# A change to a kernel

A Trainium2 kernel in raw Bass. Each change is traced through the code before it is run; then its result is given, and at the end why.

## The inputs

From the reference program:

~~~python
D_MODEL = 1024
BATCH = 1
SEQ = 2048
DEPTH = 1
DEC_BATCH = 1
DEC_SEQ = 32
PAST_LEN = 256
CHUNK = 64
D_CONV = D_MODEL // 2
D_LRU = D_MODEL - D_CONV
N_LRU_HEADS = 8
LRU_HEAD_DIM = D_LRU // N_LRU_HEADS
CONV_A_WIDTH = 3
CONV_B_WIDTH = 4
LRU_C = 8.0
N_GROUPS = 4
EXPERTS_PER_GROUP = 4
N_EXPERTS = N_GROUPS * EXPERTS_PER_GROUP
TOP_K_INNER = 2
D_EXPERT = D_MODEL // 4
D_IN_PROJ = 3 * D_CONV + 2 * D_LRU
ALPHA = (2.0 * DEPTH) ** 0.25
BETA = (8.0 * DEPTH) ** -0.25
LN_EPS = 1e-5
kernel_name = "hybrid_conv_rglru_hiermoe_stream_step"
_drawn_inputs = setup_inputs
def setup_inputs(seed: int = 0) -> dict:
    key = jax.random.key(seed)
    ks = jax.random.split(key, 24)
    f32 = jnp.float32
    nrm = lambda k, shp, s: jax.random.normal(k, shp, f32) * s
    L = DEPTH
    u = jax.random.uniform(ks[13], (L, D_LRU), f32, 0.9, 0.999)
    a_base = u ** (1.0 / LRU_C)
    return {
        "x_prompt": nrm(ks[0], (BATCH, SEQ, D_MODEL), 1.0),
        "x_sample": nrm(ks[1], (DEC_BATCH, DEC_SEQ, D_MODEL), 1.0),
        "state_conv_a": nrm(ks[2], (L, DEC_BATCH, CONV_A_WIDTH - 1, D_CONV), 1.0),
        "state_conv_b": nrm(ks[3], (L, DEC_BATCH, CONV_B_WIDTH - 1, D_LRU), 1.0),
        "state_lru_h": nrm(ks[4], (L, DEC_BATCH, D_LRU), 0.5),
        "ln1_g": 1.0 + nrm(ks[5], (L, D_MODEL), 0.02),
        "ln1_b": nrm(ks[6], (L, D_MODEL), 0.02),
        "w_in": nrm(ks[7], (L, D_MODEL, D_IN_PROJ), D_MODEL ** -0.5),
        "conv_a_w": nrm(ks[8], (L, CONV_A_WIDTH, D_CONV), CONV_A_WIDTH ** -0.5),
        "conv_b_w": nrm(ks[9], (L, CONV_B_WIDTH, D_LRU), CONV_B_WIDTH ** -0.5),
        "conv_b_bias": nrm(ks[10], (L, D_LRU), 0.02),
        "lru_wa": nrm(ks[11], (L, N_LRU_HEADS, LRU_HEAD_DIM, LRU_HEAD_DIM), LRU_HEAD_DIM ** -0.5),
        "lru_ba": nrm(ks[12], (L, D_LRU), 0.1),
        "lru_wx": nrm(ks[14], (L, N_LRU_HEADS, LRU_HEAD_DIM, LRU_HEAD_DIM), LRU_HEAD_DIM ** -0.5),
        "lru_bx": nrm(ks[15], (L, D_LRU), 0.1),
        "lru_lambda": jnp.log(a_base) - jnp.log1p(-a_base),
        "w_out": nrm(ks[16], (L, D_MODEL, D_MODEL), BETA * D_MODEL ** -0.5),
        "ln2_g": 1.0 + nrm(ks[17], (L, D_MODEL), 0.02),
        "ln2_b": nrm(ks[18], (L, D_MODEL), 0.02),
        "w_router_group": nrm(ks[19], (L, D_MODEL, N_GROUPS), D_MODEL ** -0.5),
        "w_router_expert": nrm(ks[20], (L, D_MODEL, N_EXPERTS), D_MODEL ** -0.5),
        "moe_w1": nrm(ks[21], (L, N_EXPERTS, D_MODEL, D_EXPERT), D_MODEL ** -0.5),
        "moe_w3": nrm(ks[22], (L, N_EXPERTS, D_MODEL, D_EXPERT), D_MODEL ** -0.5),
        "moe_w2": nrm(ks[23], (L, N_EXPERTS, D_EXPERT, D_MODEL), BETA * D_EXPERT ** -0.5),
    }
def setup_inputs(seed=0):
    import zlib
    import numpy as np
    out = dict(_drawn_inputs(seed))
    spreads = {}
    factors = {}
    for name, (base, spread) in spreads.items():
        noise = np.random.default_rng([zlib.crc32(name.encode()), seed]).standard_normal(out[name].shape)
        drawn = base * np.exp(spread * noise) if base else spread * noise
        out[name] = __import__('jax').numpy.asarray(drawn.astype(out[name].dtype))
    for name, factor in factors.items():
        out[name] = (out[name] * factor).astype(out[name].dtype)
    return out
~~~

## The kernel

This version passes the check below. Parts that the changes do not touch are left out, as marked.

~~~python
from contextlib import ExitStack
import concourse.bass as bass
from concourse import mybir
F32 = mybir.dt.float32
F32R = mybir.dt.float32r
I32 = mybir.dt.int32
ALU = mybir.AluOpType
ACT = mybir.ActivationFunctionType
AX = mybir.AxisListType
P = 128
D = 1024
KT = D // P
SEQ, DEC = 2048, 32
TOK = SEQ + DEC
CHUNK = 416
NCH = TOK // CHUNK
HEAD = SEQ - (NCH - 1) * CHUNK
GAP = 3
EXT = HEAD + GAP + DEC
LRU_N = EXT + 1
GROUPS = 4
MT = 5
WP = MT + 1
XP = KT // 2
NT = -(-TOK // P)
TAIL = TOK - (NT - 1) * P
ROWS = NT * P
NG, NE_G, NE = 4, 4, 16
FE = 256
FT = FE // P
TOPK = 2
STEPS = (TOPK * TOK + NE * P) // P
NR = NG + NE
ALPHA = 2.0 ** 0.25
LN_EPS = 1e-5
GELU_A, GELU_B = 0.7978845608028654, 0.7978845608028654 * 0.044715
(CA0, CA1, CA2, CB0, CB1, CB2, CB3, CBIAS, RBIAS, IBIAS, LAM, HA0, HA1, HB0, HB1, HB2, HPREV, NCOL) = range(18)
SA_P, SB_P, SA_S, SB_S, SH_P, SH_S, NST = 0, 2, 5, 7, 10, 11, 12
C_ID, C_TRI, C_ONE, C_IO = 0, P, 2 * P, 3 * P
C_DEC = 4 * P
C_THR, C_TOK, C_VAL, C_INV = (C_DEC + NG + NT * i for i in range(4))
C_SEG = C_INV + NT
C_PAD = C_SEG + NT * NE
NCONST = C_PAD + 1
def mixer_phase(nc, x_t, w_in, w_lru, chan, y_scr, states):
    with ExitStack() as ctx:
        def sb(name, shape, dt=F32):
            return ctx.enter_context(nc.sbuf_tensor(name, shape, dt))
        def sem(name):
            return ctx.enter_context(nc.semaphore(name))
# ... lines 51 to 58 left out
        par = sb("par", [P, GROUPS, NCOL])
# ... lines 60 to 78 left out
        ps = [ctx.enter_context(nc.psum_tensor(f"ps_{n}", [P, 512], F32))
# ... lines 80 to 114 left out
        def segs(last):
            return [(0, 0, HEAD), (HEAD, HEAD + GAP, DEC)] if last else [(0, 0, CHUNK)]
        block = ctx.enter_context(nc.Block())
        @block.gpsimd
        def _(pool):
            pool.dma_start(par[:], chan).then_inc(s_par, 16)
            for i in range(WP):
                if i >= 2:
                    pool.wait_ge(s_wlo, i - 1)
                dst = w_raw[:, i % 2] if i < MT else w_raw[:, i % 2, 0:2]
                src = w_in[i] if i < MT else w_lru[0]
                pool.dma_start(dst, src).then_inc(s_wraw[i % 2], 16)
            with pool.Fori(1, GROUPS) as j:
                for i in range(WP):
                    pool.wait_ge(s_wlo, j * WP + (i - 1))
                    if i < MT:
                        pool.dma_start(w_raw[:, i % 2],
                                       w_in[bass.ds(j * MT + i, 1)].rearrange("o p k n -> p (o k) n")).then_inc(s_wraw[i % 2], 16)
                    else:
                        pool.dma_start(w_raw[:, i % 2, 0:2],
                                       w_lru[bass.ds(j, 1)].rearrange("o p k n -> p (o k) n")).then_inc(s_wraw[i % 2], 16)
        @block.sync
        def _(sp):
            def load_x(c, first):
                for n in range(XP):
                    if not (first and n < 2):
                        sp.wait_ge(s_xlo, c * XP + (n - 1))
                    sp.dma_start(x_raw[:, n % 2], x_t[:, 2 * n:2 * n + 2, bass.ds(c * CHUNK, CHUNK)]).then_inc(s_xraw[n % 2], 16)
            def store_y(j, c, last):
                q = j * NCH + c
                for src, s_ready, s_out, half in ((ya, s_ya, s_ya_out, 0), (yb, s_yb, s_yb_out, GROUPS)):
                    sp.wait_ge(s_ready, q + 1)
                    row = y_scr[bass.ds(j + half, 1)].rearrange("o p t -> p (o t)")
                    if last:
                        sp.dma_start(row[:, SEQ - HEAD:SEQ], src[:, 0:HEAD]).then_inc(s_out, 16)
                        sp.dma_start(row[:, SEQ:TOK], src[:, HEAD + GAP:EXT]).then_inc(s_out, 16)
                    else:
                        sp.dma_start(row[:, bass.ds(c * CHUNK, CHUNK)], src[:, 0:CHUNK]).then_inc(s_out, 16)
            load_x(0, True)
            with sp.Fori(0, NCH - 1) as c:
                load_x(c + 1, False)
                store_y(0, c, False)
            store_y(0, NCH - 1, True)
            with sp.Fori(1, GROUPS) as j:
                with sp.Fori(0, NCH - 1) as c:
                    store_y(j, c, False)
                store_y(j, NCH - 1, True)
            sp.wait_ge(s_st, GROUPS)
            sp.dma_start(states, stash[:]).then_inc(s_st_out, 16)
            sp.wait_ge(s_st_out, 16)
            sp.wait_ge(s_ya_out, 16 * GROUPS * (NCH + 1))
            sp.wait_ge(s_yb_out, 16 * GROUPS * (NCH + 1))
        @block.tensor
        def _(pe):
            def step(j, c):
                q = j * NCH + c
                pe.wait_ge(s_xlo, (c + 1) * XP)
                free = (s_vb, s_c, s_u, s_ya, s_gel)
                for i in range(MT):
                    pe.wait_ge(s_wlo, j * WP + (i + 1))
                    pe.wait_ge(free[i], q)
                    for k in range(KT):
                        for n, (w, x) in enumerate(((w_hi, x_hi), (w_hi, x_lo), (w_lo, x_hi))):
                            mm = pe.matmul(ps[i][:, 0:CHUNK], w[:, i, k], x[:, k, bass.ds(c * CHUNK, CHUNK)],
                                           start=(k == 0 and n == 0), stop=(k == KT - 1 and n == 2))
                    mm.then_inc(s_mm[i], 1)
                pe.wait_ge(s_wlo, j * WP + WP)
                pe.wait_ge(s_xcl, q + 1)
                pe.wait_ge(s_thi, q)
                for g, bank in enumerate((ps_r, ps_i)):
                    for n, (w, x) in enumerate(((l_hi, xc_hi), (l_hi, xc_lo), (l_lo, xc_hi))):
                        mm = pe.matmul(bank[:, 0:LRU_N], w[:, g], x[:], start=(n == 0), stop=(n == 2))
                mm.then_inc(s_ri, 1)
            step(0, 0)
            with pe.Fori(1, NCH) as c:
                step(0, c)
            with pe.Fori(1, GROUPS) as j:
                with pe.Fori(0, NCH) as c:
                    step(j, c)
        def raw_piece(i):
            return (w_raw[:, i % 2], w_hi[:, i], w_lo[:, i]) if i < MT else (w_raw[:, i % 2, 0:2], l_hi[:], l_lo[:])
# ... lines 196 to 202 left out
            def split_x(c, n):
                act.wait_ge(s_xraw[n % 2], 16 * (c * (XP // 2) + (n // 2 + 1)))
                act.activation(x_hi[:, 2 * n:2 * n + 2, bass.ds(c * CHUNK, CHUNK)], x_raw[:, n % 2], ACT.Copy).then_inc(s_xhi, 1)
# ... lines 206 to 441 left out
def tiles(eng, emit):
    emit(0, 0, 0)
    emit(1, 1, 0)
    with eng.Fori(1, NT // 2) as h:
        emit(h * 2, 0, h)
        emit(h * 2 + 1, 1, h)
    emit(NT - 1, 0, NT // 2)
def project_phase(nc, y_scr, x_rows, w_out, w_router, ln, consts_in, x1_scr, acc_scr, consts, ln_sb, logits):
    with ExitStack() as ctx:
        def sb(name, shape, dt=F32):
            return ctx.enter_context(nc.sbuf_tensor(name, shape, dt))
        def sem(name):
            return ctx.enter_context(nc.semaphore(name))
# ... lines 455 to 463 left out
        x1 = sb("x1_sb", [P, 2, D])
        ax1 = sb("ax1", [P, 2, D])
# ... lines 466 to 472 left out
        eps = sb("eps", [P, 1])
        ps_m = [ctx.enter_context(nc.psum_tensor(f"ps_m{i}", [P, D], F32)) for i in range(2)]
        ps_t = ctx.enter_context(nc.psum_tensor("ps_t", [P, KT, P], F32))
        ps_l = ctx.enter_context(nc.psum_tensor("ps_l", [P, 512], F32))
# ... lines 477 to 488 left out
        s_x1, s_ax = sem("s_x1"), sem("s_ax")
        s_x1o = [sem(f"s_x1o{i}") for i in range(2)]
        s_axo = [sem(f"s_axo{i}") for i in range(2)]
        s_tr, s_x1t = sem("s_tr"), sem("s_x1t")
        s_l, s_lo = sem("s_l"), sem("s_lev")
# ... lines 494 to 496 left out
        def _(pool):
            pool.dma_start(consts[:], consts_in).then_inc(s_c, 16)
            pool.dma_start(ln_sb[:], ln).then_inc(s_c, 16)
            pool.dma_start(wr[:], w_router).then_inc(s_c, 16)
            pool.wait_ge(s_c, 48)
            pool.memset(zero[:], 0.0).then_inc(s_z, 1)
            pool.wait_ge(s_z, 1)
            pool.dma_start(x1_scr[ROWS:ROWS + P, :], zero[:]).then_inc(s_zo, 16)
            pool.dma_start(acc_scr[ROWS:ROWS + P, :], zero[:]).then_inc(s_zo, 16)
            def tile(t, par, h):
                pool.wait_ge(s_xg, t + 1)
                if not (isinstance(t, int) and t < 2):
                    pool.wait_ge(s_x1o[par], h * 16)
                    pool.wait_ge(s_tr, t - 1)
                    pool.wait_ge(s_ax, t - 1)
                pool.tensor_tensor(x1[:, par], s_sb[:, par], ln_sb[:, 1], ALU.add).then_inc(s_x1, 1)
            tiles(pool, tile)
            pool.wait_ge(s_zo, 32)
        @block.sync
        def _(sp):
            def load_w(k):
                if k >= 2:
                    sp.wait_ge(s_wlo, k - 1)
                sp.dma_start(wo_raw[:, k % 2], w_out[:, k]).then_inc(s_wraw[k % 2], 16)
            def load(t, par, h, tail=False):
                n = TAIL if tail else P
                if not (isinstance(t, int) and t < 2):
                    sp.wait_ge(s_s, t - 1)
                    sp.wait_ge(s_ylo, t - 1)
                if tail:
                    sp.wait_ge(s_pad, 1)
                sp.dma_start(y_raw[:, par, :, 0:n],
                             y_scr[:, :, bass.ds(t * P, n)].rearrange("k p t -> p k t")).then_inc(s_yraw[par], 16)
                sp.dma_start(x_in[:, par], x_rows[bass.ds(t * P, P), :]).then_inc(s_x[par], 16)
            def store(t, par, h):
                sp.wait_ge(s_x1, t + 1)
                sp.dma_start(x1_scr[bass.ds(t * P, P), :], x1[:, par]).then_inc(s_x1o[par], 16)
                sp.wait_ge(s_ax, t + 1)
                sp.dma_start(acc_scr[bass.ds(t * P, P), :], ax1[:, par]).then_inc(s_axo[par], 16)
            load(0, 0, 0)
            load_w(0)
            load_w(1)
            load(1, 1, 0)
            for k in range(2, KT):
                load_w(k)
            with sp.Fori(0, NT // 2 - 1) as h:
                for par in range(2):
                    load(h * 2 + (par + 2), par, h + 1)
                    store(h * 2 + par, par, h)
            load(NT - 1, 0, NT // 2, tail=True)
            for t in range(NT - 3, NT):
                store(t, t % 2, t // 2)
            for par in range(2):
                sp.wait_ge(s_x1o[par], 16 * (NT // 2 + 1 - par))
                sp.wait_ge(s_axo[par], 16 * (NT // 2 + 1 - par))
        @block.tensor
        def _(pe):
            def project(t, par, h):
                pe.wait_ge(s_ylo, t + 1)
                if not (isinstance(t, int) and t < 2):
                    pe.wait_ge(s_s, t - 1)
                for k in range(KT):
                    if isinstance(t, int) and t == 0:
                        pe.wait_ge(s_wlo, k + 1)
                    for n, (y, w) in enumerate(((y_hi, wo_hi), (y_hi, wo_lo), (y_lo, wo_hi))):
                        for f in range(2):
                            mm = pe.matmul(ps_m[par][:, f * 512:f * 512 + 512], y[:, par, k], w[:, k, f * 512:f * 512 + 512],
                                           start=(k == 0 and n == 0), stop=(k == KT - 1 and n == 2))
                mm.then_inc(s_m, 1)
            def turn(t, par):
                pe.wait_ge(s_x1, t + 1)
                pe.wait_ge(s_x1t, t)
                for k in range(KT):
                    mm = pe.transpose(ps_t[:, k], x1[:, par, k * P:(k + 1) * P], consts[:, C_ID:C_ID + P])
                mm.then_inc(s_tr, 1)
            def route(t, par):
                pe.wait_ge(s_x1t, t + 1)
                pe.wait_ge(s_lo, t)
                for k in range(KT):
                    mm = pe.matmul(ps_l[:, 0:NR], x1_t[:, par, k], wr[:, k], start=(k == 0), stop=(k == KT - 1))
                mm.then_inc(s_l, 1)
            pe.wait_ge(s_c, 48)
            def tile(t, par, h):
                project(t, par, h)
                if not (isinstance(t, int) and t < 2):
                    route(t - 2, par)
                if not (isinstance(t, int) and t < 1):
                    turn(t - 1, 1 - par)
            tiles(pe, tile)
            route(NT - 2, (NT - 2) % 2)
            turn(NT - 1, (NT - 1) % 2)
            route(NT - 1, (NT - 1) % 2)
        @block.scalar
        def _(act):
            def split_y(t, par, h):
                act.wait_ge(s_yraw[par], h * 16 + 16)
                if not (isinstance(t, int) and t < 2):
                    act.wait_ge(s_m, t - 1)
                act.activation(y_hi[:, par], y_raw[:, par], ACT.Copy).then_inc(s_yhi, 1)
            def turned(t, par):
                act.wait_ge(s_tr, t + 1)
                if not (isinstance(t, int) and t < 2):
                    act.wait_ge(s_l, t - 1)
                act.activation(x1_t[:, par], ps_t[:], ACT.Copy).then_inc(s_x1t, 1)
            def tile(t, par, h, more=True):
                if more:
                    split_y(t + 2, par, h + 1)
                if not (isinstance(t, int) and t < 1):
                    turned(t - 1, 1 - par)
                act.wait_ge(s_mv, t + 1)
                act.activation(std[:, par:par + 1], mv[:, par, 1:2], ACT.Sqrt, bias=eps[:]).then_inc(s_std, 1)
                act.wait_ge(s_nmr, t + 1)
                act.activation(s_sb[:, par], s_sb[:, par], ACT.Identity, scale=rstd[:, par:par + 1],
                               bias=nmr[:, par:par + 1]).then_inc(s_xn, 1)
                act.wait_ge(s_x1, t + 1)
                if not (isinstance(t, int) and t < 2):
                    act.wait_ge(s_axo[par], h * 16)
                act.activation(ax1[:, par], x1[:, par], ACT.Copy, scale=ALPHA).then_inc(s_ax, 1)
            split_y(0, 0, 0)
            for k in range(KT):
                act.wait_ge(s_wraw[k % 2], 16 * (k // 2 + 1))
                act.activation(wo_hi[:, k], wo_raw[:, k % 2], ACT.Copy).then_inc(s_whi, 1)
                if k == 1:
                    split_y(1, 1, 0)
            tile(0, 0, 0)
            tile(1, 1, 0)
            with act.Fori(1, NT // 2 - 1) as h:
                tile(h * 2, 0, h)
                tile(h * 2 + 1, 1, h)
            tile(NT - 3, 0, NT // 2 - 1)
            tile(NT - 2, 1, NT // 2 - 1, more=False)
            tile(NT - 1, 0, NT // 2, more=False)
            turned(NT - 1, 0)
        @block.vector
        def _(dve):
            def split_y(t, par):
                dve.wait_ge(s_yhi, t + 1)
                dve.tensor_tensor(y_lo[:, par], y_raw[:, par], y_hi[:, par].bitcast(F32), ALU.subtract).then_inc(s_ylo, 1)
            def logits_out(t):
                dve.wait_ge(s_l, t + 1)
                dve.tensor_copy(logits[:, bass.ds(t, 1)].rearrange("p o n -> p (o n)"), ps_l[:, 0:NR]).then_inc(s_lo, 1)
            def tile(t, par, h, more=True, pad=False):
                dve.wait_ge(s_m, t + 1)
                dve.wait_ge(s_x[par], h * 16 + 16)
                if not (isinstance(t, int) and t < 2):
                    dve.wait_ge(s_x1, t - 1)
                for f in range(2):
                    c = slice(f * 512, f * 512 + 512)
                    ins = dve.scalar_tensor_tensor(out=s_sb[:, par, c], in0=x_in[:, par, c], scalar=ALPHA,
                                                   in1=ps_m[par][:, c], op0=ALU.mult, op1=ALU.add)
                ins.then_inc(s_s, 1)
                dve.wait_ge(s_s, t + 1)
                for f in range(2):
                    ins = dve.bn_stats(stats[:, par, f], s_sb[:, par, f * 512:f * 512 + 512])
                ins.then_inc(s_bn, 1)
                dve.wait_ge(s_bn, 1)
                dve.wait_ge(s_bn, t + 1)
                dve.bn_aggr(mv[:, par], stats[:, par]).then_inc(s_mv, 1)
                if pad:
                    dve.wait_ge(s_ylo, NT - 2)
                    dve.memset(y_raw[:, 0], 0.0).then_inc(s_pad, 1)
                if more:
                    split_y(t + 2, par)
                dve.wait_ge(s_std, t + 1)
                dve.reciprocal(rstd[:, par:par + 1], std[:, par:par + 1]).then_inc(s_rstd, 1)
                dve.wait_ge(s_rstd, t + 1)
                dve.scalar_tensor_tensor(out=nmr[:, par:par + 1], in0=mv[:, par, 0:1], scalar=-1.0,
                                         in1=rstd[:, par:par + 1], op0=ALU.mult, op1=ALU.mult).then_inc(s_nmr, 1)
                dve.wait_ge(s_xn, t + 1)
                dve.tensor_tensor(s_sb[:, par], s_sb[:, par], ln_sb[:, 0], ALU.mult).then_inc(s_xg, 1)
                if not (isinstance(t, int) and t < 2):
                    logits_out(t - 2)
            dve.memset(eps[:], LN_EPS)
            dve.wait_ge(s_c, 48)
            split_y(0, 0)
            for k in range(KT):
                dve.wait_ge(s_whi, k + 1)
                dve.tensor_tensor(wo_lo[:, k], wo_raw[:, k % 2], wo_hi[:, k].bitcast(F32), ALU.subtract).then_inc(s_wlo, 1)
                if k == 1:
                    split_y(1, 1)
            tile(0, 0, 0)
            tile(1, 1, 0)
            with dve.Fori(1, NT // 2 - 1) as h:
                tile(h * 2, 0, h)
                tile(h * 2 + 1, 1, h)
            tile(NT - 3, 0, NT // 2 - 1, pad=True)
            tile(NT - 2, 1, NT // 2 - 1, more=False)
            tile(NT - 1, 0, NT // 2, more=False)
            logits_out(NT - 2)
            logits_out(NT - 1)
def route_phase(nc, consts, logits, ids, gates, plan):
    with ExitStack() as ctx:
        def sb(name, shape, dt=F32):
            return ctx.enter_context(nc.sbuf_tensor(name, shape, dt))
        def sem(name):
            return ctx.enter_context(nc.semaphore(name))
# ... lines 693 to 706 left out
        ntile, ecum, base = (ecol[:, i] for i in range(3))
# ... lines 708 to 716 left out
        cmps = sb("cmps", [1, STEPS, NE - 1])
        est = sb("est", [1, STEPS + 1])
        new = sb("new", [1, STEPS])
        ps_pos = ctx.enter_context(nc.psum_tensor("ps_pos", [P, 512], F32))
        ps_tot = ctx.enter_context(nc.psum_tensor("ps_tot", [P, 512], F32))
        ps_tab = ctx.enter_context(nc.psum_tensor("ps_tab", [P, 512], F32))
        s_dve = sem("s_rdve")
# ... lines 724 to 733 left out
        def _(act):
            act.wait_ge(s_dif, 1)
            act.activation(q4[:], lg[:], ACT.Exp).then_inc(s_exp, 1)
            act.wait_ge(s_m2, 1)
            act.activation(ex, m2, ACT.Exp).then_inc(s_exp, 1)
        @block.tensor
        def _(pe):
            a = a16[2][:].rearrange("p t g e -> p (t g e)")
            pe.wait_ge(s_asg, 1)
            pe.matmul(ps_pos[:, 0:NT * NE], consts[:, C_TRI:C_TRI + P], a, start=True, stop=True)
            pe.matmul(ps_tot[:, 0:NT * NE], consts[:, C_ONE:C_ONE + P], a, start=True, stop=True).then_inc(s_cnt, 1)
            def put(t, first, last):
                for c in range(TOPK):
                    pe.wait_ge(s_hot, t * TOPK + (c + 1))
                    pe.matmul(ps_tab[:, 0:2 * STEPS], at_lo[:, c], at_hi[:, c].rearrange("p a s -> p (a s)"),
                              start=(first and c == 0), stop=(last and c == 1)).then_inc(s_put, 1)
            put(0, True, False)
            with pe.Fori(1, NT - 1) as t:
                put(t, False, False)
            put(NT - 1, False, True)
        @block.vector
        def _(dve):
            def then(ins):
                count[0] += 1
                ins.then_inc(s_dve, 1)
                dve.wait_ge(s_dve, count[0])
            def bc(ap, n):
                return ap.unsqueeze(2).broadcast_to((P, NT, n))
# ... lines 762 to 816 left out
            then(dve.tensor_copy(slo[:], slo_i[:]))
            def put(t, first):
                one = lambda ap: ap[:, bass.ds(t, 1)]
                for c in range(TOPK):
# ... lines 821 to 832 left out
            dve.memset(est[:, 0:1], -1.0)
            then(dve.tensor_reduce(est[:, 1:], cmps[:], AX.X, ALU.add))
            dve.tensor_copy(plan[:, 0], est[:, 1:])
            then(dve.tensor_tensor(new[:], est[:, 1:], est[:, 0:STEPS], ALU.not_equal))
            dve.scalar_tensor_tensor(out=plan[:, 1], in0=est[:, 1:], scalar=float(NE - 1), in1=new[:],
                                     op0=ALU.is_lt, op1=ALU.mult)
            dve.wait_ge(s_put, NT * TOPK)
# ... lines 840 to 842 left out
def experts_phase(nc, x1_scr, acc_scr, w13, w2, consts, ids, gates, plan):
    with ExitStack() as ctx:
        def sb(name, shape, dt=F32):
            return ctx.enter_context(nc.sbuf_tensor(name, shape, dt))
        def sem(name):
            return ctx.enter_context(nc.semaphore(name))
# ... lines 849 to 864 left out
        ps_x = ctx.enter_context(nc.psum_tensor("ps_x", [P, KT, P], F32))
        ps_h = [ctx.enter_context(nc.psum_tensor(f"ps_h{i}", [P, 2 * FE], F32)) for i in range(2)]
        ps_ht = ctx.enter_context(nc.psum_tensor("ps_ht", [P, 4, P], F32))
        ps_o = [ctx.enter_context(nc.psum_tensor(f"ps_o{i}", [P, 512], F32)) for i in range(2)]
# ... lines 869 to 872 left out
        s_ids = sem("s_ids")
        s_xg = [sem(f"s_xg{i}") for i in range(2)]
        s_tx, s_xhi, s_xlo = sem("s_tx"), sem("s_xthi"), sem("s_xtlo")
        s_h, s_sil, s_hid = sem("s_hm"), sem("s_sil"), sem("s_hid")
        s_th, s_hhi, s_hlo = sem("s_th"), sem("s_hthi"), sem("s_htlo")
        s_o, s_oa, s_ov = sem("s_o"), sem("s_oa"), sem("s_ov")
        s_add = sem("s_add")
        block = ctx.enter_context(nc.Block())
        def steps(eng, emit):
            emit(0, 0, 0, True, False)
            emit(1, 1, 0, False, False)
            with eng.Fori(1, STEPS // 2 - 1) as h:
                emit(h * 2, 0, h, False, False)
                emit(h * 2 + 1, 1, h, False, False)
            emit(STEPS - 2, 0, STEPS // 2 - 1, False, False)
            emit(STEPS - 1, 1, STEPS // 2 - 1, False, True)
        def early(s, n):
            return isinstance(s, int) and s < n
        def late(s, n):
            return isinstance(s, int) and s > STEPS - 1 - n
        @block.sync
        def _(sp):
            sp.dma_start(w13_raw[:], w13[0]).then_inc(s_r13, 16)
            sp.dma_start(w2_raw[:], w2[0]).then_inc(s_r2, 16)
            with sp.Fori(1, NE) as e:
                sp.wait_ge(s_13lo, e * 2)
                sp.dma_start(w13_raw[:], w13[bass.ds(e, 1)].rearrange("o p k n -> p (o k) n")).then_inc(s_r13, 16)
                sp.wait_ge(s_2lo, e)
                sp.dma_start(w2_raw[:], w2[bass.ds(e, 1)].rearrange("o p k n -> p (o k) n")).then_inc(s_r2, 16)
        @block.gpsimd
        def _(pool):
            def gather(s, par, h):
                if not early(s, 2):
                    pool.wait_ge(s_tx, s - 1)
                if early(s, 2):
                    pool.tensor_copy(id_g[:, par:par + 1], ids[:, s:s + 1]).then_inc(s_id0, 1)
                    pool.wait_ge(s_id0, s + 1)
                else:
                    pool.tensor_copy(id_g[:, par:par + 1], ids[:, bass.ds(s, 1)]).then_inc(s_idg, 1)
                    pool.wait_ge(s_idg, 1)
                    pool.wait_ge(s_idg, s - 1)
                pool.indirect_dma_start(xg[:, par], None, x1_scr,
                                        bass.IndirectOffsetOnAxis(id_g[:, par:par + 1], 0)).then_inc(s_xg[par], 16)
            def add(s, par):
                pool.wait_ge(s_add, s * 16)
                pool.tensor_copy(id_s[:, par:par + 1], ids[:, bass.ds(s, 1)]).then_inc(s_ids, 1)
                pool.wait_ge(s_ids, 1)
                pool.wait_ge(s_ids, s + 1)
                pool.wait_ge(s_oa, s + 1)
                pool.wait_ge(s_ov, s + 1)
                pool.indirect_dma_start(acc_scr, bass.IndirectOffsetOnAxis(id_s[:, par:par + 1], 0),
                                        out[:, par], None, compute_op=ALU.add).then_inc(s_add, 16)
            def step(s, par, h, first, last):
                if not late(s, 2):
                    gather(s + 2, par, h + 1)
                if not first:
                    add(s - 1, 1 - par)
            gather(0, 0, 0)
            gather(1, 1, 0)
            steps(pool, step)
            add(STEPS - 1, (STEPS - 1) % 2)
            pool.wait_ge(s_add, STEPS * 16)
        @block.tensor
        def _(pe):
            def turn(s, par, h):
                pe.wait_ge(s_xg[par], h * 16 + 16)
                pe.wait_ge(s_xlo, s)
                for k in range(KT):
                    mm = pe.transpose(ps_x[:, k], xg[:, par, k * P:(k + 1) * P], consts[:, C_ID:C_ID + P])
                mm.then_inc(s_tx, 1)
            def output(s, expert):
                at = expert % 2
                pe.wait_ge(s_hlo, s + 1)
                pe.wait_ge(s_2lo, expert + 1)
                pe.wait_ge(s_oa, s)
                pe.wait_ge(s_ov, s)
                for k in range(FT):
                    for n, (x, w) in enumerate(((ht_hi, w2_hi), (ht_hi, w2_lo), (ht_lo, w2_hi))):
                        for f in range(2):
                            mm = pe.matmul(ps_o[f][:], x[:, k],
                                           w[:, bass.ds(at, 1), k, f * 512:f * 512 + 512].rearrange("p o n -> p (o n)"),
                                           start=(k == 0 and n == 0), stop=(k == FT - 1 and n == 2))
                mm.then_inc(s_o, 1)
            def step(s, par, h, first, last):
                expert = pe.value_load(plan[0:1, 0, bass.ds(s, 1)], min_val=0, max_val=NE - 1)
                at = expert % 2
                if not last:
                    turn(s + 1, 1 - par, h if par == 0 else h + 1)
                pe.wait_ge(s_xlo, s + 1)
                pe.wait_ge(s_13lo, expert * 2 + 2)
                if not early(s, 2):
                    pe.wait_ge(s_hid, s - 1)
                for k in range(KT):
                    for n, (x, w) in enumerate(((xt_hi, w13_hi), (xt_hi, w13_lo), (xt_lo, w13_hi))):
                        mm = pe.matmul(ps_h[par][:], x[:, par, k], w[:, bass.ds(at, 1), k].rearrange("p o n -> p (o n)"),
                                       start=(k == 0 and n == 0), stop=(k == KT - 1 and n == 2))
                mm.then_inc(s_h, 1)
                if not first:
                    output(s - 1, pe.value_load(plan[0:1, 0, bass.ds(s - 1, 1)], min_val=0, max_val=NE - 1))
                pe.wait_ge(s_hid, s + 1)
                for k in range(FT):
                    mm = pe.transpose(ps_ht[:, k], hid[:, k * P:(k + 1) * P], consts[:, C_ID:C_ID + P])
                mm.then_inc(s_th, 1)
            turn(0, 0, 0)
            steps(pe, step)
            output(STEPS - 1, pe.value_load(plan[0:1, 0, STEPS - 1:STEPS], min_val=0, max_val=NE - 1))
        HK = KT // 2
        @block.scalar
        def _(act):
            def split13(n, at):
                act.wait_ge(s_r13, n * 16 + 16)
                for i in range(2):
                    act.activation(w13_hi[:, at, i * HK:i * HK + HK].rearrange("p o k n -> p (o k) n"),
                                   w13_raw[:, i * HK:i * HK + HK], ACT.Copy).then_inc(s_13hi, 1)
            def split2(n, at):
                act.wait_ge(s_r2, n * 16 + 16)
                act.activation(w2_hi[:, at].rearrange("p o k n -> p (o k) n"), w2_raw[:], ACT.Copy).then_inc(s_2hi, 1)
            def h_hi(s):
                act.wait_ge(s_th, s + 1)
                act.activation(ht_hi[:], ps_ht[:, 0:FT], ACT.Copy).then_inc(s_hhi, 1)
            def x_hi(s, par):
                act.wait_ge(s_tx, s + 1)
                if not early(s, 2):
                    act.wait_ge(s_h, s - 1)
                act.activation(xt_hi[:, par], ps_x[:], ACT.Copy).then_inc(s_xhi, 1)
            def out_half(s, par):
                act.wait_ge(s_o, s + 1)
                if not early(s, 1):
                    act.wait_ge(s_ids, s)
                act.activation(out[:, par, 0:512], ps_o[0][:], ACT.Copy).then_inc(s_oa, 1)
            def step(s, par, h, first, last):
                expert = act.value_load(plan[0:1, 0, bass.ds(s, 1)], min_val=0, max_val=NE - 1)
                split = act.value_load(plan[0:1, 1, bass.ds(s, 1)], min_val=0, max_val=1)
                at = bass.ds((expert + 1) % 2, 1)
                if not first:
                    h_hi(s - 1)
                if not last:
                    x_hi(s + 1, 1 - par)
                with act.If(split):
                    split13(expert + 1, at)
                act.wait_ge(s_h, s + 1)
                act.wait_ge(s_hid, s)
                act.activation(sil[:], ps_h[par][:, 0:FE], ACT.Silu).then_inc(s_sil, 1)
                if not first:
                    out_half(s - 1, 1 - par)
                with act.If(split):
                    split2(expert + 1, at)
                act.wait_ge(s_sil, s + 1)
            split13(0, bass.ds(0, 1))
            split2(0, bass.ds(0, 1))
            x_hi(0, 0)
            steps(act, step)
            h_hi(STEPS - 1)
            out_half(STEPS - 1, (STEPS - 1) % 2)
        @block.vector
        def _(dve):
            def split13(n, at):
                for i in range(2):
                    dve.wait_ge(s_13hi, n * 2 + (i + 1))
                    rows = slice(i * HK, i * HK + HK)
                    dve.tensor_tensor(w13_lo[:, at, rows].rearrange("p o k n -> p (o k) n"), w13_raw[:, rows],
                                      w13_hi[:, at, rows].rearrange("p o k n -> p (o k) n").bitcast(F32),
                                      ALU.subtract).then_inc(s_13lo, 1)
            def split2(n, at):
                dve.wait_ge(s_2hi, n + 1)
                dve.tensor_tensor(w2_lo[:, at].rearrange("p o k n -> p (o k) n"), w2_raw[:],
                                  w2_hi[:, at].rearrange("p o k n -> p (o k) n").bitcast(F32),
                                  ALU.subtract).then_inc(s_2lo, 1)
            def h_lo(s):
                dve.wait_ge(s_hhi, s + 1)
                dve.tensor_tensor(ht_lo[:], ps_ht[:, 0:FT], ht_hi[:].bitcast(F32), ALU.subtract).then_inc(s_hlo, 1)
            def x_lo(s, par):
                dve.wait_ge(s_xhi, s + 1)
                dve.tensor_tensor(xt_lo[:, par], ps_x[:], xt_hi[:, par].bitcast(F32), ALU.subtract).then_inc(s_xlo, 1)
            def out_half(s, par):
                dve.wait_ge(s_o, s + 1)
                if not early(s, 1):
                    dve.wait_ge(s_ids, s)
                dve.tensor_copy(out[:, par, 512:D], ps_o[1][:]).then_inc(s_ov, 1)
            def step(s, par, h, first, last):
                expert = dve.value_load(plan[0:1, 0, bass.ds(s, 1)], min_val=0, max_val=NE - 1)
                split = dve.value_load(plan[0:1, 1, bass.ds(s, 1)], min_val=0, max_val=1)
                at = bass.ds((expert + 1) % 2, 1)
                if not first:
                    h_lo(s - 1)
                if not last:
                    x_lo(s + 1, 1 - par)
                with dve.If(split):
                    split13(expert + 1, at)
                dve.wait_ge(s_sil, s + 1)
                dve.wait_ge(s_th, s)
                dve.scalar_tensor_tensor(out=hid[:], in0=sil[:], scalar=gates[:, bass.ds(s, 1)],
                                         in1=ps_h[par][:, FE:2 * FE], op0=ALU.mult, op1=ALU.mult).then_inc(s_hid, 1)
                if not first:
                    out_half(s - 1, 1 - par)
                with dve.If(split):
                    split2(expert + 1, at)
                dve.wait_ge(s_hid, s + 1)
            split13(0, bass.ds(0, 1))
            split2(0, bass.ds(0, 1))
            x_lo(0, 0)
            steps(dve, step)
            h_lo(STEPS - 1)
            out_half(STEPS - 1, (STEPS - 1) % 2)
def finish_phase(nc, acc_scr, y_out, ln_sb):
    with ExitStack() as ctx:
        def sb(name, shape, dt=F32):
            return ctx.enter_context(nc.sbuf_tensor(name, shape, dt))
        def sem(name):
            return ctx.enter_context(nc.semaphore(name))
# ... lines 1083 to 1088 left out
        eps = sb("eps2", [P, 1])
# ... lines 1090 to 1096 left out
        def _(sp):
            for t in range(NT):
                sp.dma_start(v[:, t], acc_scr[t * P:(t + 1) * P, :]).then_inc(s_in[t], 16)
            for t in range(NT):
                n = P if t < NT - 1 else TAIL
                sp.wait_ge(s_y, t + 1)
                sp.dma_start(y_out[t * P:t * P + n, :], v[0:n, t]).then_inc(s_out, 16)
            sp.wait_ge(s_out, 16 * NT)
        @block.gpsimd
        def _(pool):
            for t in range(NT):
                pool.wait_ge(s_xg, t + 1)
                pool.tensor_tensor(v[:, t], v[:, t], ln_sb[:, 3], ALU.add).then_inc(s_y, 1)
        @block.scalar
        def _(act):
            for t in range(NT):
                act.wait_ge(s_mv, t + 1)
                act.activation(std[:, t:t + 1], mv[:, t, 1:2], ACT.Sqrt, bias=eps[:]).then_inc(s_std, 1)
                act.wait_ge(s_nmr, t + 1)
                act.activation(v[:, t], v[:, t], ACT.Identity, scale=rstd[:, t:t + 1],
                               bias=nmr[:, t:t + 1]).then_inc(s_xn, 1)
        @block.vector
        def _(dve):
            dve.memset(eps[:], LN_EPS)
            for t in range(NT):
                dve.wait_ge(s_in[t], 16)
                for f in range(2):
                    ins = dve.bn_stats(stats[:, t, f], v[:, t, f * 512:f * 512 + 512])
                ins.then_inc(s_bn, 1)
                dve.wait_ge(s_bn, t + 1)
                dve.bn_aggr(mv[:, t], stats[:, t]).then_inc(s_mv, 1)
                if t:
                    dve.wait_ge(s_xn, t)
                    dve.tensor_tensor(v[:, t - 1], v[:, t - 1], ln_sb[:, 2], ALU.mult).then_inc(s_xg, 1)
                dve.wait_ge(s_std, t + 1)
                dve.reciprocal(rstd[:, t:t + 1], std[:, t:t + 1]).then_inc(s_rstd, 1)
                dve.wait_ge(s_rstd, t + 1)
                dve.scalar_tensor_tensor(out=nmr[:, t:t + 1], in0=mv[:, t, 0:1], scalar=-1.0,
                                         in1=rstd[:, t:t + 1], op0=ALU.mult, op1=ALU.mult).then_inc(s_nmr, 1)
            dve.wait_ge(s_xn, NT)
            dve.tensor_tensor(v[:, NT - 1], v[:, NT - 1], ln_sb[:, 2], ALU.mult).then_inc(s_xg, 1)
def program(nc, x_t, x_rows, w_in, w_lru, chan, w_out, w_router, ln, w13, w2, consts_in, y_out, states):
    y_scr = nc.dram_tensor("y_scr", (KT, P, ROWS), F32, kind="Internal").ap()
    x1_scr = nc.dram_tensor("x1_scr", (ROWS + P, D), F32, kind="Internal").ap()
    acc_scr = nc.dram_tensor("acc_scr", (ROWS + P, D), F32, kind="Internal").ap()
    mixer_phase(nc, x_t, w_in, w_lru, chan, y_scr, states)
    with (nc.sbuf_tensor("consts_sb", [P, NCONST], F32) as consts, nc.sbuf_tensor("ln_sb", [P, 4, D], F32) as ln_sb,
          nc.sbuf_tensor("logits", [P, NT, NR], F32) as logits, nc.sbuf_tensor("ids", [P, STEPS], I32) as ids,
          nc.sbuf_tensor("gates", [P, STEPS], F32) as gates, nc.sbuf_tensor("plan", [1, 2, STEPS], I32) as plan):
        project_phase(nc, y_scr, x_rows, w_out, w_router, ln, consts_in, x1_scr, acc_scr, consts, ln_sb, logits)
        route_phase(nc, consts, logits, ids, gates, plan)
        experts_phase(nc, x1_scr, acc_scr, w13, w2, consts, ids, gates, plan)
# ... lines 1149 to 1197 left out
_INS = ("x_t", "x_rows", "w_in", "w_lru", "chan", "w_out", "w_router", "ln", "w13", "w2", "consts")
_OUTS = (("y_out", (TOK, D)), ("states", (P, GROUPS, NST)))
def kernel(**inputs):
# ... lines 1201 to 1206 left out
    args = [nc.dram_tensor(f"in_{n}", arrays[f"in_{n}"].shape, F32, kind="ExternalInput").ap() for n in _INS]
    args += [nc.dram_tensor(f"out_{n}", shape, F32, kind="ExternalOutput").ap() for n, shape in _OUTS]
# ... lines 1209 to 1213 left out
~~~

## The check

Each version is built for the chip and then run in the instruction-level simulator with its race detector on. The run must end, and the outputs must be finite and agree with the reference within bounds. A version can fail by a data race, a semaphore race, a deadlock, NaN or inf, wrong values, a read of memory that it has not written, or a refusal by the build. The simulator fills memory that was never written with NaN and refuses most reads of bytes that still belong to an earlier tile. The race detector takes semaphore waits and drains, with what follows from them, as order. Queue order serves between TensorE's matmuls and transposes, except in the row-tile case below; on another engine it does not order a compute instruction's write after an earlier compute instruction's read, whatever the distance. It also counts as data races, when nothing orders them, two engines on one PSUM bank and 32-partition quadrant, reads included; two matmuls from different row tiles of one tiling mode into one bank and quadrant; and two Pool instructions in which different Q7 cores both read or both write the same 16 partitions, the cores being counted from each operand's start partition. A wait on an engine's compute instruction covers its earlier compute instructions. Most reads of SBUF or PSUM bytes last written under another tensor's name are refused, padding included.

## Change 1, to the kernel above

~~~diff
--- before.py
+++ after.py
@@ -528,11 +528,6 @@
                 sp.dma_start(y_raw[:, par, :, 0:n],
                              y_scr[:, :, bass.ds(t * P, n)].rearrange("k p t -> p k t")).then_inc(s_yraw[par], 16)
                 sp.dma_start(x_in[:, par], x_rows[bass.ds(t * P, P), :]).then_inc(s_x[par], 16)
-            def store(t, par, h):
-                sp.wait_ge(s_x1, t + 1)
-                sp.dma_start(x1_scr[bass.ds(t * P, P), :], x1[:, par]).then_inc(s_x1o[par], 16)
-                sp.wait_ge(s_ax, t + 1)
-                sp.dma_start(acc_scr[bass.ds(t * P, P), :], ax1[:, par]).then_inc(s_axo[par], 16)
             load(0, 0, 0)
             load_w(0)
             load_w(1)
@@ -542,10 +537,7 @@
             with sp.Fori(0, NT // 2 - 1) as h:
                 for par in range(2):
                     load(h * 2 + (par + 2), par, h + 1)
-                    store(h * 2 + par, par, h)
             load(NT - 1, 0, NT // 2, tail=True)
-            for t in range(NT - 3, NT):
-                store(t, t % 2, t // 2)
             for par in range(2):
                 sp.wait_ge(s_x1o[par], 16 * (NT // 2 + 1 - par))
                 sp.wait_ge(s_axo[par], 16 * (NT // 2 + 1 - par))
@@ -571,7 +563,7 @@
                 mm.then_inc(s_tr, 1)
             def route(t, par):
                 pe.wait_ge(s_x1t, t + 1)
-                pe.wait_ge(s_lo, t)
+                pe.wait_ge(s_lo, t + 1)
                 for k in range(KT):
                     mm = pe.matmul(ps_l[:, 0:NR], x1_t[:, par, k], wr[:, k], start=(k == 0), stop=(k == KT - 1))
                 mm.then_inc(s_l, 1)
@@ -596,12 +588,16 @@
             def turned(t, par):
                 act.wait_ge(s_tr, t + 1)
                 if not (isinstance(t, int) and t < 2):
-                    act.wait_ge(s_l, t - 1)
+                    act.wait_ge(s_lo, t)
                 act.activation(x1_t[:, par], ps_t[:], ACT.Copy).then_inc(s_x1t, 1)
+            def store_ax(t, par):
+                act.wait_ge(s_ax, t + 1)
+                act.dma_start(acc_scr[bass.ds(t * P, P), :], ax1[:, par]).then_inc(s_axo[par], 16)
             def tile(t, par, h, more=True):
                 if more:
                     split_y(t + 2, par, h + 1)
                 if not (isinstance(t, int) and t < 1):
+                    store_ax(t - 1, 1 - par)
                     turned(t - 1, 1 - par)
                 act.wait_ge(s_mv, t + 1)
                 act.activation(std[:, par:par + 1], mv[:, par, 1:2], ACT.Sqrt, bias=eps[:]).then_inc(s_std, 1)
@@ -609,6 +605,7 @@
                 act.activation(s_sb[:, par], s_sb[:, par], ACT.Identity, scale=rstd[:, par:par + 1],
                                bias=nmr[:, par:par + 1]).then_inc(s_xn, 1)
                 act.wait_ge(s_x1, t + 1)
+                act.dma_start(x1_scr[bass.ds(t * P, P), :], x1[:, par]).then_inc(s_x1o[par], 16)
                 if not (isinstance(t, int) and t < 2):
                     act.wait_ge(s_axo[par], h * 16)
                 act.activation(ax1[:, par], x1[:, par], ACT.Copy, scale=ALPHA).then_inc(s_ax, 1)
@@ -626,6 +623,7 @@
             tile(NT - 3, 0, NT // 2 - 1)
             tile(NT - 2, 1, NT // 2 - 1, more=False)
             tile(NT - 1, 0, NT // 2, more=False)
+            store_ax(NT - 1, 0)
             turned(NT - 1, 0)
         @block.vector
         def _(dve):
@@ -666,7 +664,7 @@
                 dve.tensor_tensor(s_sb[:, par], s_sb[:, par], ln_sb[:, 0], ALU.mult).then_inc(s_xg, 1)
                 if not (isinstance(t, int) and t < 2):
                     logits_out(t - 2)
-            dve.memset(eps[:], LN_EPS)
+            dve.memset(eps[:], LN_EPS).then_inc(s_lo, 1)
             dve.wait_ge(s_c, 48)
             split_y(0, 0)
             for k in range(KT):
@@ -717,6 +715,7 @@
         cmps = sb("cmps", [1, STEPS, NE - 1])
         est = sb("est", [1, STEPS + 1])
         new = sb("new", [1, STEPS])
+        pairs = sb("pairs", [1, 1], I32)
         ps_pos = ctx.enter_context(nc.psum_tensor("ps_pos", [P, 512], F32))
         ps_tot = ctx.enter_context(nc.psum_tensor("ps_tot", [P, 512], F32))
         ps_tab = ctx.enter_context(nc.psum_tensor("ps_tab", [P, 512], F32))
@@ -833,6 +832,8 @@
             dve.memset(est[:, 0:1], -1.0)
             then(dve.tensor_reduce(est[:, 1:], cmps[:], AX.X, ALU.add))
             dve.tensor_copy(plan[:, 0], est[:, 1:])
+            then(dve.tensor_scalar(pairs[:], ecum[0:1, NE - 1:NE], float(1 - NE), None, ALU.add))
+            dve.tensor_scalar(plan[:, 2, 0:1], pairs[:], 1, None, ALU.logical_shift_right)
             then(dve.tensor_tensor(new[:], est[:, 1:], est[:, 0:STEPS], ALU.not_equal))
             dve.scalar_tensor_tensor(out=plan[:, 1], in0=est[:, 1:], scalar=float(NE - 1), in1=new[:],
                                      op0=ALU.is_lt, op1=ALU.mult)
@@ -879,17 +880,18 @@
         s_add = sem("s_add")
         block = ctx.enter_context(nc.Block())
         def steps(eng, emit):
-            emit(0, 0, 0, True, False)
-            emit(1, 1, 0, False, False)
+            pairs = eng.value_load(plan[0:1, 2, 0:1], min_val=0, max_val=(STEPS - NE) // 2) + NE // 2
+            emit(0, 0, 0, 2)
+            emit(1, 1, 0, 2)
             with eng.Fori(1, STEPS // 2 - 1) as h:
-                emit(h * 2, 0, h, False, False)
-                emit(h * 2 + 1, 1, h, False, False)
-            emit(STEPS - 2, 0, STEPS // 2 - 1, False, False)
-            emit(STEPS - 1, 1, STEPS // 2 - 1, False, True)
+                with eng.If(h < pairs - 1):
+                    emit(h * 2, 0, h, 2)
+                    emit(h * 2 + 1, 1, h, 2)
+            emit(pairs * 2 - 2, 0, pairs - 1, 1)
+            emit(pairs * 2 - 1, 1, pairs - 1, 0)
+            return pairs * 2 - 1
         def early(s, n):
             return isinstance(s, int) and s < n
-        def late(s, n):
-            return isinstance(s, int) and s > STEPS - 1 - n
         @block.sync
         def _(sp):
             sp.dma_start(w13_raw[:], w13[0]).then_inc(s_r13, 16)
@@ -915,23 +917,24 @@
                                         bass.IndirectOffsetOnAxis(id_g[:, par:par + 1], 0)).then_inc(s_xg[par], 16)
             def add(s, par):
                 pool.wait_ge(s_add, s * 16)
+                done = s + 1
+                pool.wait_ge(s_oa, done)
                 pool.tensor_copy(id_s[:, par:par + 1], ids[:, bass.ds(s, 1)]).then_inc(s_ids, 1)
                 pool.wait_ge(s_ids, 1)
-                pool.wait_ge(s_ids, s + 1)
-                pool.wait_ge(s_oa, s + 1)
-                pool.wait_ge(s_ov, s + 1)
+                pool.wait_ge(s_ids, done)
+                pool.wait_ge(s_ov, done)
                 pool.indirect_dma_start(acc_scr, bass.IndirectOffsetOnAxis(id_s[:, par:par + 1], 0),
                                         out[:, par], None, compute_op=ALU.add).then_inc(s_add, 16)
-            def step(s, par, h, first, last):
-                if not late(s, 2):
+            def step(s, par, h, left):
+                if left == 2:
                     gather(s + 2, par, h + 1)
-                if not first:
+                if not early(s, 1):
                     add(s - 1, 1 - par)
             gather(0, 0, 0)
             gather(1, 1, 0)
-            steps(pool, step)
-            add(STEPS - 1, (STEPS - 1) % 2)
-            pool.wait_ge(s_add, STEPS * 16)
+            last = steps(pool, step)
+            add(last, 1)
+            pool.wait_ge(s_add, last * 16 + 16)
         @block.tensor
         def _(pe):
             def turn(s, par, h):
@@ -953,10 +956,10 @@
                                            w[:, bass.ds(at, 1), k, f * 512:f * 512 + 512].rearrange("p o n -> p (o n)"),
                                            start=(k == 0 and n == 0), stop=(k == FT - 1 and n == 2))
                 mm.then_inc(s_o, 1)
-            def step(s, par, h, first, last):
+            def step(s, par, h, left):
                 expert = pe.value_load(plan[0:1, 0, bass.ds(s, 1)], min_val=0, max_val=NE - 1)
                 at = expert % 2
-                if not last:
+                if left:
                     turn(s + 1, 1 - par, h if par == 0 else h + 1)
                 pe.wait_ge(s_xlo, s + 1)
                 pe.wait_ge(s_13lo, expert * 2 + 2)
@@ -967,15 +970,15 @@
                         mm = pe.matmul(ps_h[par][:], x[:, par, k], w[:, bass.ds(at, 1), k].rearrange("p o n -> p (o n)"),
                                        start=(k == 0 and n == 0), stop=(k == KT - 1 and n == 2))
                 mm.then_inc(s_h, 1)
-                if not first:
+                if not early(s, 1):
                     output(s - 1, pe.value_load(plan[0:1, 0, bass.ds(s - 1, 1)], min_val=0, max_val=NE - 1))
                 pe.wait_ge(s_hid, s + 1)
                 for k in range(FT):
                     mm = pe.transpose(ps_ht[:, k], hid[:, k * P:(k + 1) * P], consts[:, C_ID:C_ID + P])
                 mm.then_inc(s_th, 1)
             turn(0, 0, 0)
-            steps(pe, step)
-            output(STEPS - 1, pe.value_load(plan[0:1, 0, STEPS - 1:STEPS], min_val=0, max_val=NE - 1))
+            last = steps(pe, step)
+            output(last, pe.value_load(plan[0:1, 0, bass.ds(last, 1)], min_val=0, max_val=NE - 1))
         HK = KT // 2
         @block.scalar
         def _(act):
@@ -1000,30 +1003,31 @@
                 if not early(s, 1):
                     act.wait_ge(s_ids, s)
                 act.activation(out[:, par, 0:512], ps_o[0][:], ACT.Copy).then_inc(s_oa, 1)
-            def step(s, par, h, first, last):
+            def step(s, par, h, left):
                 expert = act.value_load(plan[0:1, 0, bass.ds(s, 1)], min_val=0, max_val=NE - 1)
                 split = act.value_load(plan[0:1, 1, bass.ds(s, 1)], min_val=0, max_val=1)
                 at = bass.ds((expert + 1) % 2, 1)
-                if not first:
+                if not early(s, 1):
                     h_hi(s - 1)
-                if not last:
+                if left:
                     x_hi(s + 1, 1 - par)
                 with act.If(split):
                     split13(expert + 1, at)
                 act.wait_ge(s_h, s + 1)
                 act.wait_ge(s_hid, s)
                 act.activation(sil[:], ps_h[par][:, 0:FE], ACT.Silu).then_inc(s_sil, 1)
-                if not first:
+                if not early(s, 1):
                     out_half(s - 1, 1 - par)
                 with act.If(split):
                     split2(expert + 1, at)
+                act.wait_ge(s_sil, 1)
                 act.wait_ge(s_sil, s + 1)
             split13(0, bass.ds(0, 1))
             split2(0, bass.ds(0, 1))
             x_hi(0, 0)
-            steps(act, step)
-            h_hi(STEPS - 1)
-            out_half(STEPS - 1, (STEPS - 1) % 2)
+            last = steps(act, step)
+            h_hi(last)
+            out_half(last, 1)
         @block.vector
         def _(dve):
             def split13(n, at):
@@ -1049,13 +1053,13 @@
                 if not early(s, 1):
                     dve.wait_ge(s_ids, s)
                 dve.tensor_copy(out[:, par, 512:D], ps_o[1][:]).then_inc(s_ov, 1)
-            def step(s, par, h, first, last):
+            def step(s, par, h, left):
                 expert = dve.value_load(plan[0:1, 0, bass.ds(s, 1)], min_val=0, max_val=NE - 1)
                 split = dve.value_load(plan[0:1, 1, bass.ds(s, 1)], min_val=0, max_val=1)
                 at = bass.ds((expert + 1) % 2, 1)
-                if not first:
+                if not early(s, 1):
                     h_lo(s - 1)
-                if not last:
+                if left:
                     x_lo(s + 1, 1 - par)
                 with dve.If(split):
                     split13(expert + 1, at)
@@ -1063,17 +1067,18 @@
                 dve.wait_ge(s_th, s)
                 dve.scalar_tensor_tensor(out=hid[:], in0=sil[:], scalar=gates[:, bass.ds(s, 1)],
                                          in1=ps_h[par][:, FE:2 * FE], op0=ALU.mult, op1=ALU.mult).then_inc(s_hid, 1)
-                if not first:
+                if not early(s, 1):
                     out_half(s - 1, 1 - par)
                 with dve.If(split):
                     split2(expert + 1, at)
+                dve.wait_ge(s_hid, 1)
                 dve.wait_ge(s_hid, s + 1)
             split13(0, bass.ds(0, 1))
             split2(0, bass.ds(0, 1))
             x_lo(0, 0)
-            steps(dve, step)
-            h_lo(STEPS - 1)
-            out_half(STEPS - 1, (STEPS - 1) % 2)
+            last = steps(dve, step)
+            h_lo(last)
+            out_half(last, 1)
 def finish_phase(nc, acc_scr, y_out, ln_sb):
     with ExitStack() as ctx:
         def sb(name, shape, dt=F32):
@@ -1142,7 +1147,7 @@
     mixer_phase(nc, x_t, w_in, w_lru, chan, y_scr, states)
     with (nc.sbuf_tensor("consts_sb", [P, NCONST], F32) as consts, nc.sbuf_tensor("ln_sb", [P, 4, D], F32) as ln_sb,
           nc.sbuf_tensor("logits", [P, NT, NR], F32) as logits, nc.sbuf_tensor("ids", [P, STEPS], I32) as ids,
-          nc.sbuf_tensor("gates", [P, STEPS], F32) as gates, nc.sbuf_tensor("plan", [1, 2, STEPS], I32) as plan):
+          nc.sbuf_tensor("gates", [P, STEPS], F32) as gates, nc.sbuf_tensor("plan", [1, 3, STEPS], I32) as plan):
         project_phase(nc, y_scr, x_rows, w_out, w_router, ln, consts_in, x1_scr, acc_scr, consts, ln_sb, logits)
         route_phase(nc, consts, logits, ids, gates, plan)
         experts_phase(nc, x1_scr, acc_scr, w13, w2, consts, ids, gates, plan)
~~~

### Trace

1. Hunks in order.
   - project sync: `store` is removed, along with its calls.
   - project PE: `route` waits `s_lo >= t + 1`.
   - project ACT: `turned` waits `s_lo >= t`. ACT now stores `x1` (increments `s_x1o`) and, through `store_ax`, `ax1` (increments `s_axo`).
   - project DVE: the memset of `eps` increments `s_lo`.
   - route: new tensor `pairs` [1,1] I32, and a write of `plan[:, 2, 0:1]`.
   - experts `steps`: two steps, then a loop guarded by `If(h < pairs - 1)`, then two steps at register indices. `late` is removed, and `left` replaces `first, last`.
   - `add`: the wait on `s_oa` moves ahead of the copy that increments `s_ids`. The tails use `last`, and extra waits of 1 appear on `s_sil` and `s_hid`.
   - program: `plan` grows to [1, 3, STEPS].

2. Constants. TOK = 2080, so NT = 17 and NT // 2 = 8. STEPS = (4160 + 2048) // 128 = 48.

3. Waits that left with `store`: `s_x1 >= t+1` and `s_ax >= t+1` on sync. Did the loads need them? `load(t)` overwrites `y_raw[:, par]` and `x_in[:, par]`. It waits `s_s >= t-1`, so the sum of tile t-2 has read `x_in`. It also waits `s_ylo >= t-1`, so `y_lo` of t-2 has finished, and that instruction followed `s_yhi`. Neither buffer involves `x1` or `ax1`. Each parity's load semaphore is also consumed before its next DMA starts, through the same two waits.

4. Stores of `x1` on ACT. In tile t, `act.wait_ge(s_x1, t + 1)` precedes the DMA. Pool rewrites `x1[:, par]` only after `s_x1o[par] >= h*16`.
   - t=2, h=1: needs 16, from the store of tile 0.
   - t=9, h=4: needs 64, from stores 1, 3, 5, 7.
   - t=16, h=8: needs 128, from the eight even stores before it.
   The DMA of tile t follows `s_x1 >= t+1`, which follows Pool's full wait, so two DMAs of one parity never fill the same count.

5. Stores of `ax1`. `store_ax(t - 1, 1 - par)` runs in tile t after `s_ax >= t`, which is a completion wait and not mere queue order. The activation of tile t then waits `s_axo[par] >= h*16`. At t=2 the store of 0 was issued in tile 1, so 16 arrives; at t=16 the eight even stores 0 to 14 give 128. The final `store_ax(NT - 1, 0)` makes nine even stores (144), and the odd ones number eight (128). Sync waits 16*9 and 16*8, which matches. ACT is an HWDGE issuer, as the Trainium skill's page on DMA states, and this is a plain fp32 store.

6. Shifted `s_lo`. After the memset it is 1, and after `logits_out(t)` it is t+2. `route(0)` waits 1, met by the memset; `route(5)` waits 6, met by `logits_out(4)`; `route(16)` waits 17, met by `logits_out(15)`. So `ps_l` is never written while DVE reads it. All increments come from DVE, so no alternative increment can satisfy these waits.

7. `turned(t)` waits `s_lo >= t`, which means `logits_out(t-2)` is done, and that instruction waited `s_l >= t-1`. Hence the routing matmuls of t-2 have read `x1_t[:, par]`, a stricter order than before. Does it close a cycle?
   - ACT tile t calls `turned(t-1)` and needs `logits_out(t-3)`, the last thing in DVE tile t-1.
   - DVE tile t-1 needs only ACT's tile t-1 normalisation and `route(t-3)`.
   - PE issues `route(t-3)` in its tile t-1, after `turned(t-3)` from ACT tile t-2.
   Everything points backwards. The ending `turned(16)` needs 16, meaning `logits_out(14)`, inside DVE tile 16. No cycle.

8. New route instructions. `pairs` gets `ecum[NE-1] - 15`, and `then` waits before the shift reads it. The shift writes `plan[:, 2, 0:1]`. The next `then(...)` wait covers that write on the same engine. Shapes are [1,1] throughout and the value is a small integer, exact in fp32. How `ecum` is filled lies partly in lines left out (`ntile, ecum, base` is printed, its computation is not); its name and `cmps` of width NE-1 fit an inclusive tile total.

9. The arithmetic with a total T: pairs = ((T - 15) >> 1) + 8 = (T + 1) >> 1. T=33 gives 9+8=17, so 34 steps. T=48 gives 16+8=24, so 48 steps. T cannot go below 33 (4160/128 = 32.5) and reaches at most 48, so the loaded value is 9 to 16, inside `min_val=0, max_val=16`. Could a used step be dropped? For odd T the extra step is a padding one of the kind that was already executed, so none is.

10. Loop by hand for pairs=17: steps 0, 1; h=1..15 give steps 2 to 31; h=16..22 are skipped; then steps 32 (left 1) and 33 (left 0). All four compute engines evaluate the same `plan` element, so all skip together. Gathers run while left == 2, so step 31 issues gather 33, the last one. `turn(33, 1, 16)` waits `s_xg[1] >= 272` = 17 gathers of odd steps. With pairs=24, h=1..22 all run, the highest gather is 47 and `last` is 47, in bounds of `plan`, `ids` and `gates`.

11. Does sync's weight loop over NE finish if steps are skipped? It needs the splits for experts up to 14. Splits happen at the first step of an expert below 15, and every such step lies below T. Skipped steps have expert 15 and split 0.

12. `first` becomes `early(s, 1)`: true only for integer 0, so `emit(1, ...)` does handle step 0's remainder. A register `s` is always at least 2 and gives False, as needed.

13. `add(s)` now needs `s_oa >= s+1` before it raises `s_ids` to s+1. Of `s_ids`, `out_half(s)` needs only `s_ids >= s`, raised by `add(s-1)`, which needs `out_half(s-1)`. The chain descends to step 0, where no `s_ids` wait exists. Does `out` stay protected? `s_ids >= s` implies Pool passed `s_add >= (s-1)*16`, so scatter s-2 has finished with that slot. `s_ov` is still waited before the scatter, and `s_ids` before its offset is used.

14. Pool's order is gather(s+2), then add(s-1). The gather needs `turn(s)`; the add needs ACT's `out_half(s-1)`, behind `x_hi(s+1)`, fed by gather(s+1) of the earlier Pool step. No loop. The tail `add(last, 1)` uses parity 1 because 2*pairs-1 is odd, and `last*16+16` equals all scatters. The waits of 1 on `s_sil` and `s_hid` follow own-engine increments.

15. Growth is 192 bytes for `plan` and 4 for `pairs`, both small. Only element 0 of the third plan row is read, after it is written.

16. No fault stands in the printed lines. The riskiest new access is the data-dependent trip count read from `plan[0:1, 2, 0:1]`. It is closed by `+ NE // 2` restoring ceil(T/2) and by the identical guard on all four engines. What remains uncertain is the unseen computation of `ecum` and the builder's handling of nested `If`. The forecast is a pass.

Verdict before the run: it passes the check (chance of passing: 84 in 100).

### Result

The version passed the check.

## Why change 1 passed

A near version was refused by the build:

~~~text
negative_wait: it waits on a semaphore against a negative constant, or a register that may be negative, for which a chip waits for ever: leave such a wait out: ['Activation_tmp_4971', 'Activation_tmp_5031', 'Activation_tmp_5038', 'DVE_tmp_5547', 'DVE_tmp_5613', 'DVE_tmp_5622', 'PE_tmp_4172', 'PE_tmp_4193', 'PE_tmp_4210', 'Pool_tmp_3396', 'Pool_tmp_3405', 'Po
~~~

From that version to this one (the hunks that bear on the fault; 6 others are left out):

~~~diff
--- before.py
+++ after.py
@@ -833,5 +833,5 @@
             then(dve.tensor_reduce(est[:, 1:], cmps[:], AX.X, ALU.add))
             dve.tensor_copy(plan[:, 0], est[:, 1:])
-            then(dve.tensor_scalar(pairs[:], ecum[0:1, NE - 1:NE], 1.0, None, ALU.add))
+            then(dve.tensor_scalar(pairs[:], ecum[0:1, NE - 1:NE], float(1 - NE), None, ALU.add))
             dve.tensor_scalar(plan[:, 2, 0:1], pairs[:], 1, None, ALU.logical_shift_right)
             then(dve.tensor_tensor(new[:], est[:, 1:], est[:, 0:STEPS], ALU.not_equal))
@@ -881,5 +881,5 @@
         block = ctx.enter_context(nc.Block())
         def steps(eng, emit):
-            pairs = eng.value_load(plan[0:1, 2, 0:1], min_val=NE // 2, max_val=STEPS // 2)
+            pairs = eng.value_load(plan[0:1, 2, 0:1], min_val=0, max_val=(STEPS - NE) // 2) + NE // 2
             emit(0, 0, 0, 2)
             emit(1, 1, 0, 2)
~~~

The easiest place to break is the register-valued step index of the last two calls, `emit(pairs * 2 - 2, ...)` and `emit(pairs * 2 - 1, ...)`, which feeds waits such as `s_hid, s - 1`. The line that keeps it right is `value_load(..., min_val=0, max_val=(STEPS - NE) // 2) + NE // 2`. With loaded value x, s is 2x + 14, so s - 1 is 2x + 13: not negative even at x = 0.

The near version loaded `pairs` itself with `min_val=NE // 2`. There s is 2x - 2 and s - 1 is 2x - 3, negative if x is taken only as non-negative. Its message, `a register that may be negative`, lists names on Activation, DVE, PE and Pool, the four engines that run `steps`. The message prints neither constants nor source lines. That the check ignored the declared minimum is likely, not shown.

The rule comes from the message. The values agree: `float(1 - NE)` then the shift and + 8 give ((T - 15) >> 1) + 8 = (T + 1) >> 1, as before. At T = 33 both give 17, so near-version waits would not really have been negative. The other edits turn on no negative constant; which faults they prevent is not run.

On a chip. No chip run of this version is shown, and a pass in the simulator leaves that open.

The trace in hindsight. The forecast was right. Steps 9 and 10 decided it: the bias restores ceil(T/2), and the recounted cases 17 and 24 pairs give 34 and 48 steps. The trace never asked whether a wait on a register could be judged negative, so it saw what `+ NE // 2` computes but not why it is split off.

Step 7 is false in "needs only ACT's tile t-1 normalisation and `route(t-3)`": DVE tile t-1 also waits on `s_m`, `s_x[par]`, `s_x1` and, through `split_y`, `s_yhi`. Its no-cycle finding stands.

Step 8 rested on the unseen computation of `ecum`, step 16 left the builder's handling of nested `If` open; the pass settles both for this check and its inputs.

To carry over. When a trip count becomes a loaded register, expand every wait value to coefficient times the register plus a constant, and check that it stays non-negative with the register at zero, since a declared `min_val` may not satisfy the build.
